# A change to a kernel

A Trainium2 kernel in Tile. Each change is traced through the code before it is run; then its result is given, and at the end why.

## The inputs

From the reference program:

~~~python
D_MODEL = 1024
BATCH = 1
SEQ = 256
DEPTH = 2
DEEPNORM_ALPHA = (2 * DEPTH) ** 0.25
DEEPNORM_BETA = (8 * DEPTH) ** -0.25
LN_EPS = 1e-5
RMS_EPS = 1e-6
NUM_BUCKETS = 32
REL_MAX_DIST = 2048
REL_HEADS = 4
GDN_HEADS = 6
GDN_DK = 128
GDN_DV = 128
GDN_CONV = 4
GDN_CHUNK = 64
GDN_QK = GDN_HEADS * GDN_DK
GDN_V = GDN_HEADS * GDN_DV
SWA_CONFIGS = ((128, 1), (512, 4), (2048, 16))
SWA_GROUPS = len(SWA_CONFIGS)
SWA_HEADS = 4
SWA_HEAD_DIM = 64
SWA_BLOCK = 128
SWA_QKV = SWA_GROUPS * SWA_HEADS * SWA_HEAD_DIM
SWA_OUT = SWA_HEADS * SWA_HEAD_DIM
DIFF_HEADS = 4
DIFF_HEAD_DIM = 64
DIFF_QK = DIFF_HEADS * 2 * DIFF_HEAD_DIM
DIFF_V = DIFF_HEADS * 2 * DIFF_HEAD_DIM
Q_BLOCK = 128
GLA_HEADS = 4
GLA_DK = 64
GLA_DV = 128
GLA_GATE_RANK = 16
GLA_GATE_TAU = 16.0
GLA_CHUNK = 64
GLA_QK = GLA_HEADS * GLA_DK
GLA_V = GLA_HEADS * GLA_DV
D_FF = 2816
FFN_CONV = 3
EVEN_SIZES = (GDN_QK, GDN_QK, GDN_V, GDN_V, GDN_HEADS, GDN_HEADS, SWA_QKV, SWA_QKV, SWA_QKV)
N_MIXERS = 2
def setup_inputs(seed=0):
    out = dict(first_inputs(seed))
    for name, value in second_inputs(seed + 1).items():
        if name != "x":
            out[name + "_2"] = value
    return out
def setup_inputs(seed=0):
    import zlib
    import numpy as np
    out = dict(_drawn_inputs(seed))
    spreads = {}
    factors = {'gdn_norm_w': 3.852,
     'diff_lambda': 3.701,
     'diff_norm_w': 2.851,
     'gla_b_gate': 3.303,
     'gla_norm_w': 3.129,
     'ffn_conv_b': 2.767,
     'ret_gn_g_2': 8.0,
     'router_b_2': 4.097}
    for name, (base, spread) in spreads.items():
        noise = np.random.default_rng([zlib.crc32(name.encode()), seed]).standard_normal(out[name].shape)
        drawn = base * np.exp(spread * noise) if base else spread * noise
        out[name] = jnp.asarray(drawn.astype(out[name].dtype))
    for name, factor in factors.items():
        out[name] = (out[name] * factor).astype(out[name].dtype)
    return out
~~~

## The kernel

This version passes the check below. Parts that the changes do not touch are left out, as marked.

~~~python
import math
from contextlib import ExitStack, contextmanager
from itertools import zip_longest
import numpy as np
import concourse.bass as bass
import concourse.tile as tile
from concourse import mybir
F32 = mybir.dt.float32
F32R = mybir.dt.float32r
I32 = mybir.dt.int32
BF16 = mybir.dt.bfloat16
U8 = mybir.dt.uint8
AF = mybir.ActivationFunctionType
ALU = mybir.AluOpType
AX = mybir.AxisListType
PSUM = bass.MemoryType.PSUM
DRAM = bass.MemoryType.DRAM
P = 128
S = 256
NT = S // P
D = 1024
KD = D // P
D_FF = 2816
NFF = D_FF // P
LN_EPS = 1e-5
RMS_EPS = 1e-6
ALPHA = 4.0 ** 0.25
BIG = 1e30
GDN_H = 6
SWA_H = 4
# ... lines 31 to 36 stand in the diff
LAM_INIT = 0.8 - 0.6 * math.exp(-0.3 * 1)
def _consts():
    f = np.float32
    k = np.arange(P)[:, None]
    i = np.arange(P)[None, :]
    parts = {}
    parts["U"] = (k <= i)
    parts["U16"] = (k <= i) / 16.0
# ... lines 45 to 53 left out
    for g, m in enumerate((
# ... lines 55 to 62 left out
    parts["iota64"] = np.broadcast_to(np.arange(64, dtype=f)[None, :], (P, 64))
# ... lines 64 to 70 left out
    off, cols, pos = {}, [], 0
    for n, a in parts.items():
        a = np.asarray(a, f)
        off[n] = (pos, a.shape[1])
        pos += a.shape[1]
        cols.append(a)
# ... lines 77 to 90 left out
    return cf, off, np.ascontiguousarray(ci).view(np.int32), np.ascontiguousarray(oh)
CF, CFO, CI, OH = _consts()
class Chain:
    def __init__(self, gen, slot, ready=None, done=None):
        self.gen, self.slot, self.ready, self.done = gen, slot, ready, done
class Net:
    AHEAD_L = 5
    AHEAD_S = 2
    def __init__(self, ctx, tc, T, log=None):
        self.ctx, self.tc, self.nc, self.T = ctx, tc, tc.nc, T
        nc = self.nc
        e = ctx.enter_context
# ... lines 103 to 109 stand in the diff
        self.act = e(tc.tile_pool(name="act", bufs=1))
        self.sm = e(tc.tile_pool(name="sm", bufs=4))
        self.pmm = e(tc.tile_pool(name="pmm", bufs=3, space=PSUM))
        self.dram = e(tc.tile_pool(name="dram", bufs=1, space=DRAM))
        self.wq = self.wr = self.lnlast = None
        self.n = 0
        self.flip = 0
        self.defers = []
        self.flags = set()
        self.mhalf = self.const.tile([P, 8], F32, name="mhalf")
        nc.gpsimd.memset(self.mhalf, -0.5)
        self.ones = self.const.tile([P, P], F32, name="ones")
        nc.vector.memset(self.ones, 1.0)
        self.ident = self.const.tile([P, P], F32, name="ident")
        nc.gpsimd.memset(self.ident, 0.0)
        nc.gpsimd.affine_select(
            self.ident, self.ident, pattern=[[-1, P]], compare_op=ALU.not_equal,
            fill=1.0, base=0, channel_multiplier=1,
        )
    @contextmanager
    def segment(self, ny):
        with self.tc.tile_pool(name=self.nm("hl"), bufs=3) as self.hl, \
                self.tc.tile_pool(name=self.nm("yp"), bufs=ny) as self.yp, \
                self.tc.tile_pool(name=self.nm("lp"), bufs=1) as self.lp, ExitStack() as self.xps:
            self.xp = self.xps.enter_context(self.tc.tile_pool(name=self.nm("xp"), bufs=1))
            yield
            if self.rec:
                self.ends.append(len(self.splits))
    def nm(self, s):
        self.n += 1
        return f"{s}_{self.n}"
    def defer(self, fn, ticks=1):
        self.defers.append([ticks, fn])
    def tick(self):
        run = []
        for d in self.defers:
            d[0] -= 1
            if d[0] < 0:
                run.append(d)
# ... lines 149 to 151 left out
    def flush(self):
        while self.defers:
            self.tick()
    def drive(self, filler=None, chains=(), per=1):
        pend, active = list(chains), []
        alive = filler is not None
        def fill(n):
            nonlocal alive
            for _ in range(n):
# ... lines 161 to 168 left out
        while True:
            busy = {c.slot for c in active}
# ... lines 171 to 209 left out
    def bank(self):
        return self.pmm.tile([P, 512], F32, tag="mm", name=self.nm("ps"))
    def psum_phase(self, **tags):
        assert sum(tags.values()) <= 5
        self.pcn = tags
        return self.tc.tile_pool(name=self.nm("pph"), bufs=1, space=PSUM)
    def cb(self, tag):
        return self.pc.tile([P, 512], F32, tag=tag, bufs=self.pcn[tag], name=self.nm("pc"))
    def copy(self, out, in_):
        self.flip ^= 1
        if self.flip:
            self.nc.scalar.activation(out, in_, AF.Copy)
        else:
            self.nc.vector.tensor_copy(out, in_)
    def hilo(self, hi, lo, src):
        self.nc.scalar.activation(hi, src, AF.Copy)
        self.nc.vector.tensor_tensor(lo, src, hi.bitcast(F32), op=ALU.subtract)
    def rsqrt(self, out, v, n):
        self.nc.gpsimd.tensor_tensor(out, v, self.mhalf[:, :n], op=ALU.pow)
    def lnset(self, name="natural_log_exp_and_others"):
        self.tc.keep_in_program_order(self.nc.scalar.preload_act_table_set(name))
    @contextmanager
    def ordered(self, *engines):
# ... lines 233 to 235 left out
        last = {}
        for i in list(bb[n:]):
            if i.engine in engines:
                if i.engine in last:
                    self.tc.add_manual_dep(
                        i, last[i.engine],
                        mybir.DependencyInfo(mybir.DependencyClass.NoSync, mybir.DependencyReason.DATA),
                        reason="ordered")
                last[i.engine] = i.name
    def bcast_row(self, pool, src_row, n, tag):
        nc = self.nc
        t = pool.tile([P, n], F32, tag=tag, name=self.nm("bc"), bufs=1)
        r = self.lp.tile([P, D], F32, tag="row", bufs=1, name=self.nm("row"))
# ... lines 249 to 251 left out
    def cols(self, pool, src, n, m, tag):
        r = self.lp.tile([P, D], F32, tag="row", bufs=1, name=self.nm("cr"))[:, : m * P]
        r = r.rearrange("p (m c) -> p m c", m=m)
        for a, b, sr in src:
            self.nc.gpsimd.dma_start(r[:n, a:b, :], sr)
        return self.cols_of(pool, r, n, m, tag)
    def cols_of(self, pool, r, n, m, tag):
        ps = self.bank()
        o = pool.tile([P, m, n], F32, tag=tag, name=self.nm("cc"), bufs=1)
        for j in range(m):
            self.nc.tensor.transpose(ps[:, j * n : j * n + n], r[:n, j, :], self.ident[:n, :n])
        self.nc.vector.tensor_copy(o.rearrange("p m n -> p (m n)"), ps[:, : m * n])
        return o
    def bcast_dma(self, out, src, q):
        q.dma_start(out, bass.AP(tensor=src.tensor, offset=src.offset, ap=[[0, P], [1, out.shape[1]]]))
    def wload(self, src, shape, ring="w"):
# ... lines 268 to 274 stand in the diff
            self._loads_to(i + self.AHEAD_L)
# ... lines 276 to 283 stand in the diff
            t = pool.tile([P, 2048], F32, tag="w", name=self.nm("w"))
# ... lines 285 to 291 stand in the diff
        return self.ltile[i]
    def wsplit(self, i, cut=lambda v: v):
        j = self.si
        self.si += 1
        if self.rec:
            self.splits.append((i, cut))
        self._splits_to(j if self.rec else j + self.AHEAD_S, j)
        return self.stile.pop(j)
    def _splits_to(self, last, j):
        if not self.rec:
            last = min(last, next(e for e in self.ends if e > j) - 1)
        while self.snext <= last:
            i, cut = self.splits[self.snext]
            self._loads_to(i)
            v = cut(self.ltile[i])
            a, n = v.shape[1], int(np.prod(v.shape[1:]))
            h = self.hl.tile([P, 1024], F32R, tag="wh", name=self.nm("wh"))[:, :n]
            l = self.hl.tile([P, 1024], F32R, tag="wl", name=self.nm("wl"))[:, :n]
            if len(v.shape) == 4:
                s = lambda u: u.rearrange("p (a c b) -> p a c b", a=a, c=v.shape[2])
# ... lines 312 to 314 left out
            if len(v.shape) == 3:
                self.hilo(h, l, v)
            self.stile[self.snext] = (h, l)
# ... lines 318 to 324 left out
    def mm3(self, ps, lh, ll, rh, rl, first, last):
        mm = self.nc.tensor.matmul
        mm(ps, lh, rh, start=first, stop=False)
        mm(ps, lh, rl, start=False, stop=False)
        mm(ps, ll, rh, start=False, stop=last)
    def newxT(self):
        xh = self.xp.tile([P, KD, S], F32R, tag="xh", name=self.nm("xh"))
        xl = self.xp.tile([P, KD, S], F32R, tag="xl", name=self.nm("xl"))
        return xh, xl
    def build_xT(self, xn, cols=None, fill=None):
        nc = self.nc
        xh, xl = self.newxT()
        with self.tc.tile_pool(name=self.nm("bx"), bufs=2) as bp:
            for t in range(NT):
                if fill is not None:
                    self.drive(fill[t])
                for b in range(0, KD, 4):
                    ps = self.bank()
                    for j in range(4):
                        nc.tensor.transpose(ps[:, j * P : j * P + P],
                                            xn[:, t, (b + j) * P : (b + j + 1) * P], self.ident)
                    v = lambda u: u[:, b : b + 4, t * P : t * P + P]
                    lo = nc.vector
                    src = ps.rearrange("p (j c) -> p j c", j=4)
                    if cols is not None:
                        s_ = bp.tile([P, 4, P], F32, tag="bx", name=self.nm("bx"))
                        for j in range(4):
                            self.affine(s_[:, j, :], src[:, j, :], cols, b + j, j % 2)
                        src = s_
# ... lines 354 to 370 left out
        ps = self.bank()[:, :S]
        wh, wl = self.wsplit(piece, cut)
        ps = ps[: wh.shape[2]]
# ... lines 374 to 379 left out
    def projN(self, piece, c, x, post, first=False):
# ... lines 381 to 388 left out
        for k0, t in order:
# ... lines 390 to 414 left out
    def outproj(self, wd, ys, acc, n):
        last = []
# ... lines 417 to 442 left out
    def outproj_ln(self, wd, ys, x, gate=None):
        if gate is not None:
            self.xps.close()
            self.wqs = ExitStack()
            self.wq = self.wqs.enter_context(self.tc.tile_pool(
                name=self.nm("wq"), bufs=NQ, side=bass.opposite_side(self.tc.default_side)))
        with self.tc.tile_pool(name=self.nm("op"), bufs=1) as op, self.psum_phase(acc=4, x=1) as self.pc:
            if gate is not None:
                gate = self.ada_gate(op, gate)
            acc = self.newacc()
# ... lines 453 to 459 left out
        T, q = self.T, self.nc.gpsimd
# ... lines 461 to 467 left out
        ps = self.bank()
# ... lines 469 to 482 left out
    def ln_cols(self, s, i, j, ada=None):
        tt = self.nc.vector.tensor_tensor
# ... lines 485 to 487 left out
        sc, sh = self.adac[:, ada, 8:16], self.adac[:, ada, :8]
# ... lines 489 to 493 left out
    def ln_fix(self, rows, x, s, i, j, c=0, n=D):
        nc = self.nc
        x = x[:, :, c : c + n]
        for m, op in ((0, ALU.mult), (1, ALU.add)):
            src = self.T[("ln_g", "ln_b")[m] + ("", "_2")[s]][i, j : j + 1, c : c + n]
# ... lines 499 to 504 left out
    def ln_sums(self, tmp, x, acc, gate, paced, away):
        nc = self.nc
        V = nc.vector
# ... lines 508 to 522 left out
        def end(t):
# ... lines 524 to 551 left out
    def ln(self, tmp, x, acc, gate=None, end=None, paced=True):
# ... lines 553 to 560 left out
        if end is not None:
            (g, b), out = end
            V, G = nc.vector, nc.gpsimd
            for t, h in ((0, 1), (0, 0), (1, 0), (1, 1)):
                sl = slice(h * 512, h * 512 + 512)
# ... lines 566 to 591 left out
    def silu2(self, out, y, tmp):
        self.nc.scalar.activation(tmp, y, AF.Tanh, scale=0.5)
        self.nc.vector.scalar_tensor_tensor(out, tmp, 1.0, y, op0=ALU.add, op1=ALU.mult)
    def ffn(self, layer, xn, x):
        nc, T = self.nc, self.T
# ... lines 597 to 599 left out
        with self.tc.tile_pool(name=self.nm("ffn"), bufs=2) as fp, self.psum_phase(acc=4, x=1) as self.pc:
            acc = self.newacc()
# ... lines 602 to 604 left out
            cw = fp.tile([P, 4, n2], F32, name="ffcw", bufs=1)
            nc.vector.tensor_copy(cw[:, :, :NFF], ct[:, :, :NFF])
            nc.vector.tensor_scalar(cw[:, :, NFF:], ct[:, :, NFF:], 0.5, None, op0=ALU.mult)
            def unit(f, ws):
                o = (f % 2) * P
                ys = [fp.tile([P, S], F32, tag=f"ffy{s}", name=self.nm("ffy")) for s in range(2)]
# ... lines 611 to 623 left out
            def work():
                pend = []
                for f in range(NFF):
                    if f % 2 == 0:
                        ws = [self.wload(wup[:, :, s, f * P : f * P + 2 * P], [P, KD, 2 * P]) for s in range(2)]
                        wd = self.wload(wdn[:, f : f + 2, :], [P, 2, D])
# ... lines 630 to 639 left out
        nc, T = self.nc, self.T
        rel = self.rel = self.fst.tile([P, SWA_H, 256], F32, name="relT")
        tmp = pool.tile([P, 6, P], F32, tag="spT", name=self.nm("relA"), bufs=1).rearrange("p a b -> p (a b)")
        oh, line = tmp[:32, :384], tmp[:SWA_H, 384:]
# ... lines 644 to 652 left out
        ps = self.bank()
# ... lines 654 to 672 left out
        nc.vector.tensor_reduce(m, sc, axis=AX.X, op=ALU.max, negate=True)
# ... lines 674 to 685 left out
    def even_mixer(self, xn, n_ada=0):
        nc, T, tc = self.nc, self.T, self.tc
# ... lines 688 to 691 left out
        with tc.tile_pool(name="em", bufs=2) as gp, self.psum_phase(c0=2, c1=2, x=1) as self.pc:
# ... lines 693 to 847 left out
        nc, T = self.nc, self.T
# ... lines 849 to 858 left out
        ps = self.bank()
# ... lines 860 to 877 left out
        for _ in range(12):
            yield
        ps = self.bank()
# ... lines 881 to 899 left out
        tt, stt, ts = nc.vector.tensor_tensor, nc.vector.scalar_tensor_tensor, nc.vector.tensor_scalar
        mm = nc.tensor.matmul
        c = gs["c"]
        self.flags.add(("go", h))
        bank = lambda: self.cb(f"c{h % 2}")
        if h % 2 == 0:
            gs["on", h] = (gp.tile([P, NT, 2 * P], F32, tag="gon", name=self.nm("gon")),
                           self.sm.tile([P, NT, 2], F32, tag="goss", name=self.nm("goss")))
        on, ss = gs["on", h - h % 2]
# ... lines 909 to 969 left out
        ps = bank()
# ... lines 971 to 998 left out
        pd = bank()
# ... lines 1000 to 1008 left out
        pd = bank()
# ... lines 1010 to 1015 left out
        po = bank()
# ... lines 1017 to 1043 left out
    def odd_mixer(self, x, xn, n_ada=0):
        nc, T, tc = self.nc, self.T, self.tc
        win = T["w_in_odd"][0].rearrange("(k p) c -> p k c", p=P)
        fl = self.flags
        tt, stt = nc.vector.tensor_tensor, nc.vector.scalar_tensor_tensor
        mm = nc.tensor.matmul
        act = nc.scalar.activation
        with tc.tile_pool(name="om", bufs=2) as op, self.psum_phase(d0=1, d1=1, g=3) as self.pc:
# ... lines 1052 to 1295 left out
        for _ in range(min(n, len(self.adaq))):
# ... lines 1297 to 1327 left out
    def sb_attention(self, x, xn):
        nc, T, tc = self.nc, self.T, self.tc
        win = T["sb_w_in_2"][0].rearrange("(k p) c -> p k c", p=P)
        fl = self.flags
        mm, act = nc.tensor.matmul, nc.scalar.activation
        tt, stt = nc.vector.tensor_tensor, nc.vector.scalar_tensor_tensor
        ys = [None] * 8
        with tc.tile_pool(name="sb", bufs=2) as sp, self.psum_phase(z0=2, z1=2, o=1) as self.pc:
            one = lambda shape, nm: sp.tile(shape, F32, name=nm, bufs=1)
# ... lines 1337 to 1363 left out
            def pair(b):
                zs = [self.cb(f"z{b % 2}") for _ in range(2)]
                for kt in range(2):
                    for e in range(2):
                        sl = slice(e * 64, e * 64 + 64)
# ... lines 1369 to 1393 left out
                po = self.cb("o")
# ... lines 1395 to 1411 left out
    def rot_tables(self, pool):
        nc, T = self.nc, self.T
        ts, stt, act = nc.vector.tensor_scalar, nc.vector.scalar_tensor_tensor, nc.scalar.activation
# ... lines 1415 to 1419 left out
        src = T["positions_2"]
# ... lines 1421 to 1424 left out
        ts(ang, ang, fr, None, op0=ALU.mult)
# ... lines 1426 to 1434 left out
        for nmt, sh in (("rotc", 0.25), ("rots", 0.0)):
# ... lines 1436 to 1446 left out
    def retention(self, x, xn):
        nc, T, tc = self.nc, self.T, self.tc
        win = T["ret_w_in_2"][0].rearrange("(k p) c -> p k c", p=P)
        fl = self.flags
        mm, tt, ts = nc.tensor.matmul, nc.vector.tensor_tensor, nc.vector.tensor_scalar
        ys = [None] * 16
        with tc.tile_pool(name="rt", bufs=2) as rp, self.psum_phase(r=2, o=3) as self.pc:
# ... lines 1454 to 1492 left out
            def pair(hp):
                q, k, v = st[hp, 0], st[hp, 1], st["v", hp]
                pss = [self.cb("r") for _ in range(2)]
                for kt in range(2):
                    for a in range(2):
                        for e in range(2):
                            sl = slice(e * 64, e * 64 + 64)
# ... lines 1500 to 1510 left out
                for e in range(2):
                    po = self.cb("o")
# ... lines 1513 to 1527 left out
                for e in range(2):
                    while ("rg", hp, e) not in fl:
                        yield
                    for t in range(NT):
                        i = 2 * e + t
                        sl = slice(e * 256, e * 256 + 256)
# ... lines 1534 to 1555 left out
    def router(self, mp, hT):
        nc, T = self.nc, self.T
        tt, stt, ts = nc.vector.tensor_tensor, nc.vector.scalar_tensor_tensor, nc.vector.tensor_scalar
        red = nc.vector.tensor_reduce
        mm = nc.tensor.matmul
        E = N_EXP
        new = lambda n, *s: mp.tile([P, NT, *s], F32, tag="r_" + n, name=self.nm("r" + n), bufs=1)
        rw, rb, cst = self.moe_c
        ps = self.bank()
# ... lines 1565 to 1569 left out
        ps = self.bank()
# ... lines 1571 to 1575 left out
        l4, G = lg.rearrange("p t (g c) -> p (t g) c", c=4), NT * 4
        g4 = lambda v: v.rearrange("p (t g) -> p t g", t=NT)
        one = lambda v: v[:, :, None].to_broadcast([P, G, 4])
# ... lines 1579 to 1581 left out
        mx, pr, sm = new("mx", 1), new("pr", E + 8), new("sm", 1)
# ... lines 1583 to 1587 left out
        red(mx, g4(v1), axis=AX.X, op=ALU.max)
        tt(v2, v2, lx, op=ALU.max)
# ... lines 1590 to 1593 left out
        w2, w1 = tile("w2", G), tile("w1", G)
        tt(w2, v2, v1, op=ALU.subtract)
        nc.scalar.activation(w2, w2, AF.Exp)
        rk = cst["rk4"]
        def first(oh, v, m, r, n):
            b4 = lambda u: u[:, :, None].to_broadcast([P, n, 4])
            tt(oh, v, b4(m), op=ALU.is_ge)
            yield
            tt(oh, oh, rk[:, None, :].to_broadcast([P, n, 4]), op=ALU.mult)
            yield
            red(r, oh, axis=AX.X, op=ALU.max)
# ... lines 1605 to 1607 left out
        def groups():
            red(sm, pr[:, :, :E], axis=AX.X, op=ALU.add)
# ... lines 1610 to 1612 left out
            tt(pr[:, :, E:], pr[:, :, E:], bc(sm, 8), op=ALU.mult)
            yield
            tt(gs, pr[:, :, E : E + 4], pr[:, :, E + 4 :], op=ALU.add)
            yield
            red(gm, gs, axis=AX.X, op=ALU.max)
            yield
            yield from first(og, gs, gm, tile("gr", NT), NT)
        def members():
            yield from first(o1, l4, v1, tile("r1", G), G)
            stt(l4, o1, -BIG * 100.0, l4, op0=ALU.mult, op1=ALU.add)
            yield
            yield from first(o2, l4, v2, tile("r2", G), G)
            tt(sel, o1, o2, op=ALU.add)
            yield
        def weights():
            ts(w1, w2, 1.0, None, op0=ALU.add)
# ... lines 1629 to 1634 left out
        o1, o2, sel = tile("o1", G, 4), tile("o2", G, 4), tile("sel", G, 4)
        comb = new("comb", E)
        for _ in zip_longest(members(), groups(), weights()):
            pass
        ob = one(og.rearrange("p t g -> p (t g)"))
        s16 = lambda v: v.rearrange("p (t g) c -> p t (g c)", t=NT)
        c4 = comb.rearrange("p t (g c) -> p (t g) c", c=4)
        sb = tile("sb", NT, E, dt=BF16)
        tt(sb.rearrange("p t (g c) -> p (t g) c", c=4), sel, ob, op=ALU.mult)
        tt(sel, sel, ob, op=ALU.mult)
        tt(o1, o1, one(w1), op=ALU.mult)
        tt(o2, o2, one(w2), op=ALU.mult)
        tt(o1, o1, o2, op=ALU.add)
        tt(c4, o1, ob, op=ALU.mult)
        ps = self.bank()
        mm(ps[:, : 2 * E], cst["Lst16"], sb.rearrange("p t e -> p (t e)"), start=True, stop=False)
        mm(ps[:, E : 2 * E], cst["ones16"], sb[:, 0, :], start=False, stop=True)
        for t in range(NT):
            mm(ps[:, 2 * E : 3 * E], cst["ones16"], sb[:, t, :], start=t == 0, stop=t == 1)
# ... lines 1654 to 1669 stand in the diff
        nc.gpsimd.memset(rw, 0.0)
        nc.gpsimd.dma_start(rw[:, :, :N_EXP], T["router_w_2"].rearrange("(k p) e -> p k e", p=P))
        rb = pool.tile([P, N_EXP], F32, name="rbias")
        src = T["router_b_2"]
        nc.gpsimd.dma_start(rb, bass.AP(tensor=src.tensor, offset=src.offset, ap=[[0, P], [1, N_EXP]]))
        cst = self.cload(pool, "iota64", "rk16", "rk4", "sel16")
        cst.update(self.cload(pool, "Lst"))
        for n, v in (("Lst", cst["Lst"]), ("ones", self.ones)):
            cst[n + "16"] = pool.tile([P, P], BF16, name=n + "16")
            nc.gpsimd.tensor_copy(cst[n + "16"], v)
        self.moe_c = rw, rb, cst
    def moe(self, layer, xn, out=None):
        nc, T, tc = self.nc, self.T, self.tc
        tt, stt, ts = nc.vector.tensor_tensor, nc.vector.scalar_tensor_tensor, nc.vector.tensor_scalar
        mm = nc.tensor.matmul
        ia = 2 * layer + 1
# ... lines 1686 to 1714 stand in the diff
                    ps = self.bank()
                    for j in range(4):
                        nc.tensor.transpose(ps[:, j * P : j * P + P], xn[:, t, (b + j) * P : (b + j + 1) * P],
# ... lines 1718 to 1739 stand in the diff
                            mm(ps[:, k * P : k * P + P], xn[:, t, (4 * a + k) * P : (4 * a + k + 1) * P],
                               pef[:, t, :], start=t == 0, stop=t == 1)
# ... lines 1742 to 1881 stand in the diff
    pass
def network(tc, T, log):
    with ExitStack() as ctx:
        net = Net(ctx, tc, T, log)
        nc = net.nc
        x = net.newx()
        net.lnset("exp_and_others")
        for t in range(NT):
            nc.sync.dma_start(x[:, t, :], T["x"][0][t * P : t * P + P, :])
        with net.segment(8), tc.tile_pool(name="fst", bufs=1) as net.fst:
            ada2 = lambda: [net.ada(n) for n in N_ADA[2:4]]
            for layer in range(2):
                if layer == 0:
                    ys = net.even_mixer(x, N_ADA[0])
                    net.outproj_ln(T["w_out_even"][0], ys, x)
                else:
                    ys = net.odd_mixer(xT, x, N_ADA[1])
                    net.outproj_ln(T["w_out_odd"][0], ys, x)
                xT = net.build_xT(x, net.ln_cols(0, layer, 0), ada2())
                net.ffn(layer, x, xT)
                if layer == 0:
                    xT = net.build_xT(x, net.ln_cols(0, layer, 1), ada2())
        mc = ctx.enter_context(tc.tile_pool(name="mc", bufs=1))
        net.moe_consts(mc)
        with net.segment(8):
            net.drive(net.ada(48))
            xT = net.build_xT(x, net.ln_cols(0, 1, 1, 0))
            ys = net.sb_attention(xT, x)
            net.outproj_ln(T["sb_w_out_2"][0], ys, x, 0)
        net.moe(0, x)
        with net.segment(16):
            xT = net.build_xT(x, net.ln_cols(1, 0, 1, 2))
            ys = net.retention(xT, x)
            net.outproj_ln(T["ret_w_out_2"][0], ys, x, 2)
        net.moe(1, x, T["out"][0].rearrange("(t p) d -> p t d", p=P))
        if net.rec:
            raise _Recorded((net.loads, net.splits, net.ends))
_CONSTS = {"cf": CF, "ci": CI, "oh": OH}
def kernel(**inputs):
# ... lines 1921 to 1923 left out
    def build(log):
        nc = bacc.Bacc("TRN2", target_bir_lowering=False, num_devices=1)
        T = {
            n: nc.dram_tensor(f"in_{n}_dram", a.shape, mybir.dt.from_np(a.dtype), kind="ExternalInput").ap()
            for n, a in arrays.items()
        }
        T["out"] = nc.dram_tensor("out_0_dram", (1, S, D), F32, kind="ExternalOutput").ap()
# ... lines 1931 to 1940 left out
~~~

## The check

Each version is built for the chip and then run in the instruction-level simulator with its race detector on. The run must end, and the outputs must be finite and agree with the reference within bounds. A version can fail by a data race, a semaphore race, a deadlock, NaN or inf, wrong values, a read of memory that it has not written, or a refusal by the build. The simulator fills memory that was never written with NaN and refuses most reads of bytes that still belong to an earlier tile. Tile gives a tile its slot at its first write; tiles of one tag take their slots in the order in which the code first writes them, while other ready work may be reordered; a deadlock over slots is found when the kernel is built.

## Change 1, to the kernel above

~~~diff
--- before.py
+++ after.py
@@ -31,6 +31,7 @@
 GRP = 3
 RET_H = 8
 N_EXP = 16
+NX = 7
 NW, NQ, NR = 6, 8, 4
 N_ADA = (18, 17, 3, 0)
 TP_MID, TP_LO = 0.0019350051879882812, 3.01991598195675e-07
@@ -103,7 +104,7 @@
         self.rec = log is None
         self.loads, self.splits, self.ends = ([], [], []) if log is None else log
         self.li = self.si = self.lnext = self.snext = 0
-        self.ltile, self.stile = {}, {}
+        self.ltile, self.stile, self.dyn = {}, {}, {}
         self.byname = {a.tensor.name: a.tensor for a in T.values()}
         self.const = e(tc.tile_pool(name="const", bufs=1))
         self.wp = e(tc.tile_pool(name="wp", bufs=NW))
@@ -268,7 +269,8 @@
         i = self.li
         self.li += 1
         if self.rec:
-            self.loads.append((src.tensor.name, src.offset, [list(a) for a in src.ap], shape, ring))
+            at = src if isinstance(src, tuple) else (src.tensor.name, src.offset, [list(a) for a in src.ap])
+            self.loads.append((at, shape, ring))
         if self.rec:
             self._loads_to(i)
         else:
@@ -276,8 +278,10 @@
         return i
     def _loads_to(self, i):
         while self.lnext <= min(i, len(self.loads) - 1):
-            name, off, ap, shape, ring = self.loads[self.lnext]
+            src, shape, ring = self.loads[self.lnext]
             if ring == "wq" and self.wq is None or ring == "wr" and self.wr is None:
+                break
+            if src[0] == "dynamic" and src not in self.dyn:
                 break
             n = int(np.prod(shape[1:]))
             pool = {"w": self.wp, "wq": self.wq, "wr": self.wr}[ring]
@@ -285,7 +289,11 @@
             v = t[:, :n]
             if len(shape) == 3:
                 v = v.rearrange("p (a b) -> p a b", a=shape[1])
-            self.nc.sync.dma_start(v, bass.AP(tensor=self.byname[name], offset=off, ap=ap))
+            if src[0] == "dynamic":
+                src = self.dyn[src]()
+            else:
+                src = bass.AP(tensor=self.byname[src[0]], offset=src[1], ap=src[2])
+            self.nc.sync.dma_start(v, src)
             self.ltile[self.lnext] = v
             self.lnext += 1
     def wtile(self, i):
@@ -1654,16 +1662,47 @@
         slot = new("slot", E)
         stt(slot, ps[:, : 2 * E].rearrange("p (t e) -> p t e", t=NT), 1000.0, s16(sel), op0=ALU.add, op1=ALU.mult)
         ts(slot, slot, -1000.0, None, op0=ALU.add)
-        cnt = mp.tile([P, 8], F32, name=self.nm("cnt"), bufs=1, tag="r_cnt")
-        ex8 = mp.tile([P, 3, 8], F32, name=self.nm("ex8"), bufs=1, tag="r_ex8")
-        exi = mp.tile([P, 8], I32, name=self.nm("exi"), bufs=1, tag="r_exi")
-        red(cnt, ps[:, 2 * E : 3 * E].rearrange("p (a b) -> p a b", b=2), axis=AX.X, op=ALU.max)
-        for r in range(3):
-            ts(ex8[:, r, :], cnt, 64.0 * (r + 1), None, op0=ALU.is_gt)
-        tt(ex8[:, 0, :], ex8[:, 0, :], ex8[:, 1, :], op=ALU.add)
-        tt(ex8[:, 0, :], ex8[:, 0, :], ex8[:, 2, :], op=ALU.add)
-        nc.vector.tensor_copy(exi, ex8[:, 0, :])
-        return slot, comb, exi
+        cnt = mp.tile([P, E], F32, name=self.nm("cnt"), bufs=1, tag="r_cnt")
+        nc.vector.tensor_copy(cnt, ps[:, 2 * E : 3 * E])
+        return slot, comb, cnt
+    def extra_units(self, mp, cnt):
+        nc = self.nc
+        E = N_EXP
+        G = nc.vector
+        tt, ts = G.tensor_tensor, G.tensor_scalar
+        io = self.moe_c[2]["iota64"]
+        tile = lambda n, *s, dt=F32: mp.tile([P, *s], dt, tag="u_" + n, name=self.nm("u" + n), bufs=1)
+        x, y, one = tile("x", E), tile("y", E), tile("one", E)
+        ts(x, cnt, 64.0, None, op0=ALU.is_gt)
+        for r in (2, 3):
+            ts(y, cnt, 64.0 * r, None, op0=ALU.is_gt)
+            tt(x, x, y, op=ALU.add)
+        c = [tile("c0", E), tile("c1", E)]
+        G.tensor_copy(c[0], x)
+        s = 1
+        while s < E:
+            G.tensor_copy(c[1][:, :s], c[0][:, :s])
+            tt(c[1][:, s:], c[0][:, s:], c[0][:, : E - s], op=ALU.add)
+            c.reverse()
+            s *= 2
+        c = c[0]
+        b = lambda v: v[:, None, :].to_broadcast([P, NX, E])
+        iu = io[:, :NX, None].to_broadcast([P, NX, E])
+        m, w = tile("m", NX, E), tile("w", NX, E)
+        tt(m, b(c), iu, op=ALU.is_gt)
+        tt(x, c, x, op=ALU.subtract)
+        tt(w, b(x), iu, op=ALU.is_le)
+        tt(m, m, w, op=ALU.mult)
+        off, ex, exi = tile("off", NX), tile("ex", NX + 1), tile("exi", NX + 1, dt=I32)
+        tt(w, m, b(x), op=ALU.mult)
+        nc.vector.tensor_reduce(off, w, axis=AX.X, op=ALU.add)
+        tt(off, off, io[:, :NX], op=ALU.subtract)
+        ts(off, off, 64.0, -64.0, op0=ALU.mult, op1=ALU.add)
+        tt(w, m, b(io[:, :E]), op=ALU.mult)
+        nc.vector.tensor_reduce(ex[:, :NX], w, axis=AX.X, op=ALU.add)
+        G.tensor_copy(ex[:, NX:], c[:, E - 1 :])
+        G.tensor_copy(exi, ex)
+        return m, off, exi
     def moe_consts(self, pool):
         T, nc = self.T, self.nc
         rw = pool.tile([P, KD, 32], F32, name="rw")
@@ -1686,29 +1725,44 @@
         scale, shift = self.adac[:, ia, 8:16], self.adac[:, ia, :8]
         cols = self.ln_cols(1, layer, 0, ia)
         cst = self.moe_c[2]
-        wg = T["moe_w_gate_2"][layer].rearrange("e (k p) f -> e p k f", p=P)
-        wu = T["moe_w_up_2"][layer].rearrange("e (k p) f -> e p k f", p=P)
-        wd = T["moe_w_down_2"][layer].rearrange("e (k p) d -> e p k d", p=P)
+        dram = [T[f"moe_w_{n}_2"][layer] for n in ("gate", "up", "down")]
+        wg, wu, wd = (w.rearrange("e (k p) f -> e p k f", p=P) for w in dram)
         NP = N_EXP // 2
         with self.wqs, tc.tile_pool(name=self.nm("wr"), bufs=NR) as self.wr, \
                 tc.tile_pool(name=self.nm("moe"), bufs=1) as mp, \
                 self.psum_phase(acc=4, x=1) as self.pc:
             pieces, nload, NB = {}, 0, NQ + NW + NR
+            def part(u, m, a):
+                d, n = dram[m], (512, 512, 256)[m]
+                v = d[bass.ds(unit_at(u), 1), a * n : a * n + n, :]
+                return v.rearrange("o (k p) f -> p (o k) f", p=P)
+            def ask(pr, m, e, a):
+                nonlocal nload
+                step, w = (4, 4, 2)[m], (wg, wu, wd)[m]
+                if pr < NP:
+                    src = w[2 * pr + e][:, a * step : a * step + step, :]
+                else:
+                    src = ("dynamic", layer, m, a)
+                    self.dyn[src] = lambda: part(0, m, a)
+                i = self.wload(src, [P, step, w.shape[3]],
+                               ring=("wq" if nload % NB < NQ else "w" if nload % NB < NQ + NW else "wr"))
+                pieces.setdefault((pr, m), []).append(i)
+                nload += 1
             order = [(0, 0)]
             for pr in range(NP):
                 order += [(pr, 1), *([(pr + 1, 0)] if pr < NP - 1 else []), (pr, 2)]
             for pr, m in order:
-                step, w = (4, 4, 2)[m], (wg, wu, wd)[m]
                 for a in range(2):
                     for e in range(2):
-                        i = self.wload(w[2 * pr + e][:, a * step : a * step + step, :], [P, step, w.shape[3]],
-                                       ring=("wq" if nload % NB < NQ else "w" if nload % NB < NQ + NW else "wr"))
-                        pieces.setdefault((pr, m), []).append(i)
-                        nload += 1
-            end = pieces[NP - 1, 2][-1]
-            self._loads_to(pieces[0, 0][0] + NB - 1)
-            follow = lambda pr, m: self._loads_to(min(pieces[pr, m][-1] + NB, end + NW - 1))
-            big = lambda tag, shape, dt=F32, bufs=1: mp.tile(shape, dt, tag=tag, name=self.nm(tag), bufs=bufs)
+                        ask(pr, m, e, a)
+            shared = None
+            def big(tag, shape, dt=F32, bufs=1):
+                if shared is not None and tag in shared:
+                    return shared[tag]
+                t = mp.tile(shape, dt, tag=tag, name=self.nm(tag), bufs=bufs)
+                if shared is not None:
+                    shared[tag] = t
+                return t
             hT = big("y", [P, KD, S])
             for t in range(NT):
                 for b in range(0, KD, 4):
@@ -1718,22 +1772,25 @@
                                             self.ident)
                     for j in range(4):
                         self.affine(hT[:, b + j, t * P : t * P + P], ps[:, j * P : j * P + P], cols, b + j, j % 2)
-            slot, comb, exi = self.router(mp, hT)
+            slot, comb, cnt = self.router(mp, hT)
             io = cst["iota64"]
             acc = self.newacc()
-            vals = [nc.values_load(exi[:1, pr : pr + 1], min_val=0, max_val=3) for pr in range(NP)]
+            extra = {}
+            def unit_at(u):
+                if u not in extra:
+                    extra[u] = nc.values_load(extra["exi"][:1, u : u + 1], engines=[mybir.EngineType.SP],
+                                              min_val=0, max_val=N_EXP - 1)
+                return extra[u]
             fin = list(cols)
-            def gather(pr, xs=None, pt=None, cw=None, r=None):
-                so = slot[:, :, 2 * pr : 2 * pr + 2]
-                if r is not None:
-                    s0, so = so, big("so", [P, NT, 2])
-                    ts(so, s0, -64.0 * (r + 1), None, op0=ALU.add)
+            def gather(so, cb, bufs=2):
+                xs, pt = big("xs", [P, KD, P], bufs=bufs), big("pt", [P, S], F32R, bufs=3)
+                cw = big("cw", [P, 1], bufs=2)
                 pe = big("pe", [P, NT, 2, 64])
                 for t in range(NT):
                     tt(pe[:, t], io[:, None, :].to_broadcast([P, 2, 64]),
                        so[:, t, :, None].to_broadcast([P, 2, 64]), op=ALU.is_equal)
                 pef = pe.rearrange("p t e s -> p t (e s)")
-                for a in range(2 if xs is not None else 0):
+                for a in range(2):
                     ps = self.bank()
                     for k in range(4):
                         for t in range(NT):
@@ -1742,140 +1799,172 @@
                     for k in range(4):
                         self.affine(xs[:, 4 * a + k, :], ps[:, k * P : k * P + P],
                                     fin, 4 * a + k, k % 2)
-                if pt is None:
-                    return
                 ps = self.bank()
+                n = cb.shape[2]
                 for t in range(NT):
-                    mm(ps[:, 256:272], pef[:, t, :], comb[:, t, :], start=t == 0, stop=t == 1)
+                    mm(ps[:, 256 : 256 + n], pef[:, t, :], cb[:, t, :], start=t == 0, stop=t == 1)
                 for t in range(NT):
                     nc.tensor.transpose(ps[:, t * P : t * P + P], pef[:, t, :], self.ident)
                 for e in range(2):
                     sl = slice(64 * e, 64 * e + 64)
-                    ts(cw[sl], ps[sl, 256 + 2 * pr + e : 257 + 2 * pr + e], 0.5, None, op0=ALU.mult)
+                    ts(cw[sl], ps[sl, 256 + e : 257 + e], 0.5, None, op0=ALU.mult)
                 self.copy(pt, ps[:, :S])
-            def up(pr, m, xs, ps, k0=0, k1=KD):
-                wt = [self.wtile(i) for i in pieces[pr, m]]
-                for k in range(k0, k1):
-                    for e in range(2):
-                        mm(ps[64 * e : 64 * e + 64, :], xs[:, k, 64 * e : 64 * e + 64],
-                           wt[2 * (k // 4) + e][:, k % 4, :], start=k == 0, stop=k == KD - 1)
-                return ps
-            def flip(h, hT):
-                ps = self.bank()
-                for f in range(4):
-                    nc.tensor.transpose(ps[:, f * P : f * P + P], h[:, f * P : f * P + P], self.ident)
-                self.copy(hT, ps)
-            def down(pr, hT, hf, ps):
-                wt = [self.wtile(i) for i in pieces[pr, 2]]
-                for f in range(4):
-                    for e in range(2):
-                        mm(ps[64 * e : 64 * e + 64, :], hT[:, f * P + 64 * e : f * P + 64 * e + 64],
-                           wt[2 * (f // 2) + e][:, f % 2, hf * 512 : hf * 512 + 512], start=f == 0, stop=f == 3)
-                return ps
+                return xs, pt, cw
             def weigh(y, pd, cw):
                 nc.scalar.activation(y[:, 0, :], pd, AF.Copy, scale=cw)
                 stt(y[:, 1, :], pd, cw, y[:, 0, :].bitcast(F32), op0=ALU.mult, op1=ALU.subtract)
-            def scatter(pt, ys, hfs=(0, 1), first=False, last=False):
-                for t in range(NT):
-                    for hf, y in zip(hfs, ys):
-                        for v in range(2):
-                            i = mm(acc[t][hf], pt[:, t * P : t * P + P], y[:, v, :],
-                                   start=first and v == 0, stop=last and v == 1)
-                            tc.keep_in_program_order(i)
-            extra = {}
-            def extra_gate(pr, r=0):
-                if r == 0:
-                    extra[pr] = (big("ho", [P, 3, 512], bufs=2), big("po", [P, S], F32R, bufs=2),
-                                 big("cwo", [P, 1], bufs=2), big("xo", [P, KD, P]))
-                ho, po, cwo, xo = extra[pr]
-                with tc.If(vals[pr] > r):
-                    if r < 2:
-                        extra_gate(pr, r + 1)
-                    gather(pr, xo, *((po, cwo) if r == 0 else (None, None)), r=r)
-                    self.silu2(ho[:, r, :], up(pr, 0, xo, self.bank()), ho[:, r, :])
-                if r == 0:
-                    follow(pr, 0)
-            def extra_up(pr, r=0):
-                ho, _, _, xo = extra[pr]
-                with tc.If(vals[pr] > r):
-                    if r > 0:
-                        gather(pr, xo, r=r)
-                    tt(ho[:, r, :], ho[:, r, :], up(pr, 1, xo, self.bank()), op=ALU.mult)
-                    flip(ho[:, r, :], ho[:, r, :])
-                    if r < 2:
-                        extra_up(pr, r + 1)
-                if r == 0:
-                    follow(pr, 1)
-            def extra_down(pr, r=0):
-                ho, po, cwo, _ = extra[pr]
-                with tc.If(vals[pr] > r):
-                    if r > 0:
-                        gather(pr, pt=po, cw=cwo, r=r)
+            class Pair:
+                n = 512
+                def __init__(s, pr):
+                    s.pr = pr
+                def wt(s, m):
+                    return [self.wtile(i) for i in pieces[s.pr, m]]
+                def slots(s):
+                    so = slot[:, :, 2 * s.pr : 2 * s.pr + 2]
+                    return gather(so, comb[:, :, 2 * s.pr : 2 * s.pr + 2])
+                def up(s, m, xs, ps):
+                    wt = s.wt(m)
+                    for k in range(KD):
+                        for e in range(2):
+                            mm(ps[64 * e : 64 * e + 64, :], xs[:, k, 64 * e : 64 * e + 64],
+                               wt[2 * (k // 4) + e][:, k % 4, :], start=k == 0, stop=k == KD - 1)
+                    return ps
+                def down(s, hT, cw):
+                    wt = s.wt(2)
+                    y = big("y", [P, 2, 2, 512], F32R)
                     for hf in range(2):
-                        y = big("yx", [P, 2, 512], F32R)
-                        weigh(y, down(pr, ho[:, r, :], hf, self.bank()), cwo)
-                        scatter(po, [y], (hf,))
-                    if r < 2:
-                        extra_down(pr, r + 1)
-                if r == 0:
-                    follow(pr, 2)
-            def slots(pr):
-                xs, pt, cw = big("xs", [P, KD, P], bufs=2), big("pt", [P, S], F32R, bufs=3), big("cw", [P, 1], bufs=2)
-                gather(pr, xs, pt, cw)
-                return xs, pt, cw
-            def gate(pr, xs):
-                ps = up(pr, 0, xs, self.bank() if pr else self.cb("x"))
-                h = big("h", [P, 512])
+                        ps = self.cb("x") if hf == 0 else self.bank()
+                        for f in range(4):
+                            for e in range(2):
+                                mm(ps[64 * e : 64 * e + 64, :], hT[:, f * P + 64 * e : f * P + 64 * e + 64],
+                                   wt[2 * (f // 2) + e][:, f % 2, hf * 512 : hf * 512 + 512],
+                                   start=f == 0, stop=f == 3)
+                        weigh(y[:, hf], ps, cw)
+                    return y
+                def scatter(s, pt, y, first=False):
+                    for t in range(NT):
+                        for hf in range(2):
+                            for v in range(2):
+                                i = mm(acc[t][hf], pt[:, t * P : t * P + P], y[:, hf, v, :],
+                                       start=first and v == 0, stop=False)
+                                tc.keep_in_program_order(i)
+            class Unit(Pair):
+                n = 256
+                def __init__(s, u, wt=None):
+                    s.u = u
+                    s.wt = wt or (lambda m: [self.wtile(i) for i in pieces[NP, m]])
+                def slots(s):
+                    m, off = extra["m"], extra["off"]
+                    w = big("uw", [P, 2, NT, N_EXP])
+                    so, cb = big("uso", [P, NT, 2]), big("ucb", [P, NT, 2])
+                    b = m[:, s.u : s.u + 1, :].to_broadcast([P, NT, N_EXP])
+                    tt(w[:, 0], slot, b, op=ALU.mult)
+                    tt(w[:, 1], comb, b, op=ALU.mult)
+                    for i, o in enumerate((so, cb)):
+                        nc.vector.tensor_reduce(o[:, :, 0], w[:, i], axis=AX.X, op=ALU.add)
+                    ts(so[:, :, 0], so[:, :, 0], off[:, s.u : s.u + 1], None, op0=ALU.add)
+                    for o in (so, cb):
+                        nc.vector.tensor_copy(o[:, :, 1], o[:, :, 0])
+                    return gather(so, cb)
+                def up(s, m, xs, ps):
+                    wt = s.wt(m)
+                    for k in range(KD):
+                        for e in range(2):
+                            mm(ps[64 * e : 64 * e + 64, :256], xs[:, k, 64 * e : 64 * e + 64],
+                               wt[k // 4][:, k % 4, 256 * e : 256 * e + 256], start=k == 0, stop=k == KD - 1)
+                    return ps[:, :256]
+                def down(s, hT, cw):
+                    wt = s.wt(2)
+                    y = big("yu", [P, 2, 512], F32R, bufs=2)
+                    ps = self.cb("x")
+                    for f in range(4):
+                        for e in range(2):
+                            c = (f % 2) * P + 64 * (f // 2)
+                            mm(ps[64 * e : 64 * e + 64, :], hT[:, c : c + 64],
+                               wt[f // 2][:, f % 2, e * 512 : e * 512 + 512], start=f == 0, stop=f == 3)
+                    weigh(y, ps, cw)
+                    return y
+                def scatter(s, pt, y, last=False):
+                    for t in range(NT):
+                        for hf in range(2):
+                            sl = slice(64 * hf, 64 * hf + 64)
+                            for v in range(2):
+                                i = mm(acc[t][hf], pt[sl, t * P : t * P + P], y[sl, v, :],
+                                       start=False, stop=last and v == 1)
+                                tc.keep_in_program_order(i)
+            def gate(it, xs, ps):
+                ps = it.up(0, xs, ps)
+                h = big("h", [P, 512])[:, : it.n]
                 self.silu2(h, ps, h)
                 return h
-            xs, pt, cw = slots(0)
-            h = gate(0, xs)
-            extra_gate(0)
+            def flip(h):
+                n = h.shape[1]
+                ps = self.bank()
+                for f in range(n // P):
+                    nc.tensor.transpose(ps[:, f * P : f * P + P], h[:, f * P : f * P + P], self.ident)
+                hT = big("hT", [P, 512])[:, :n]
+                self.copy(hT, ps[:, :n])
+                return hT
+            def more(u):
+                with tc.If(extra["n"] > u):
+                    wt = {}
+                    for m in range(3):
+                        wt[m] = []
+                        for a in range(2):
+                            k = (4, 4, 2)[m]
+                            if ("w", m, a) not in shared:
+                                ring = self.wr if m < 2 else self.wq
+                                shared["w", m, a] = ring.tile([P, 2048], F32, tag="w", name=self.nm("wx"))
+                            v = shared["w", m, a].rearrange("p (a b) -> p a b", a=k)
+                            nc.sync.dma_start(v, part(u, m, a))
+                            wt[m].append(v)
+                    it = Unit(u, wt.get)
+                    xs, pt, cw = it.slots()
+                    h = gate(it, xs, self.bank())
+                    tt(h, h, it.up(1, xs, self.bank()), op=ALU.mult)
+                    it.scatter(pt, it.down(flip(h), cw))
+                    if u < NX - 1:
+                        more(u + 1)
+            its = [Pair(pr) for pr in range(NP)] + [Unit(0)]
+            cur = its[0].slots()
+            h = gate(its[0], cur[0], self.cb("x"))
             back = None
-            for pr in range(NP):
-                last = pr == NP - 1
-                ps = up(pr, 1, xs, self.cb("x") if pr else self.bank(), 0, 4)
-                if pr > 0:
-                    extra_down(pr - 1)
-                up(pr, 1, xs, ps, 4)
+            for n, it in enumerate(its):
+                last = n == NP
+                xs, pt, cw = cur
+                ps = it.up(1, xs, self.cb("x") if n else self.bank())
+                if n == NP - 2:
+                    extra["m"], extra["off"], extra["exi"] = self.extra_units(mp, cnt)
+                    for m in range(3):
+                        for a in range(2):
+                            ask(NP, m, 0, a)
                 tt(h, h, ps, op=ALU.mult)
                 if not last:
-                    nxt = slots(pr + 1)
-                if pr == 0:
+                    cur = its[n + 1].slots()
+                if n == 0:
                     for hf in range(2):
                         self.ln_fix(big("yx", [P, 2, 512]), xn, 1, layer, 0, hf * 512, 512)
                     fin[:] = scale, shift
-                if pr > 1:
-                    scatter(*back)
-                extra_up(pr)
-                hT = big("hT", [P, 512])
-                flip(h, hT)
+                if n > 0:
+                    back[0].scatter(*back[1:], **({"first": True} if n == 1 else {}))
+                hT = flip(h)
                 if not last:
-                    h = gate(pr + 1, nxt[0])
+                    h = gate(its[n + 1], cur[0], self.bank())
                 else:
                     tail, grow = (self.wq.tile([P, 2048], F32, tag="w", name=self.nm("tail")) for _ in range(2))
                     tail = tail.rearrange("p (t c) -> p t c", t=NT)
                     self.ada_gate_to(grow, ia)
-                y = big("y", [P, 2, 2, 512], F32R)
-                ys = y[:, 0], y[:, 1]
-                pd = down(pr, hT, 0, self.cb("x"))
-                weigh(ys[0], pd, cw)
-                if not last:
-                    extra_gate(pr + 1)
-                pd = down(pr, hT, 1, self.bank())
-                weigh(ys[1], pd, cw)
-                if pr == 0:
-                    scatter(pt, ys, first=True)
-                back = pt, ys
-                if not last:
-                    xs, pt, cw = nxt
+                back = it, pt, it.down(hT, cw)
             if out is not None:
-                gb = [big("xs", [P, D], bufs=2) for _ in range(2)]
+                gb = [big("gb", [P, D], bufs=2) for _ in range(2)]
                 for m in range(2):
                     nc.sync.dma_start(gb[m][:1], T[("ln_g_2", "ln_b_2")[m]][layer, 1:2, :])
                     nc.gpsimd.partition_broadcast(gb[m], gb[m][:1], channels=P)
-            extra_down(NP - 1)
-            scatter(*back, last=True)
+            extra["n"] = nc.values_load(extra["exi"][:1, NX : NX + 1], min_val=0, max_val=NX)
+            shared = {}
+            more(1)
+            shared = None
+            back[0].scatter(*back[1:], last=True)
             self.ln(tail, xn, acc, grow[:, :D], None if out is None else (gb, out), paced=False)
         self.wq = self.wr = None
 class _Recorded(Exception):
~~~

### Trace

**Step 1. Hunks in order.**
- `NX = 7`: the ceiling on overflow units.
- `self.dyn`: a dict from a dynamic source key to a builder of the address pattern.
- `wload`/`_loads_to`: a log entry becomes `(at, shape, ring)`; a `"dynamic"` entry stops the loader until its key is registered.
- `router`: returns `cnt` [P,16] in place of `exi`.
- `extra_units`: new VectorE work on `u_*` tiles, giving `m`, `off`, `exi`.
- `moe` head: `part`, `ask`, and a `big` with a `shared` cache; `follow` is removed.
- `gather`: takes `so`, `cb`; makes `xs`, `pt`, `cw`.
- `Pair`, `Unit`, `more`: the eight pairs, one static unit, then six nested conditional units. The `big` tags added are `yu`, `uw`, `uso`, `ucb`, `gb`; those gone are `ho`, `po`, `cwo`, `xo`, `so`.

**Step 2. Is seven units enough?**
There are 256 tokens with two experts each, so 512 assignments. An expert with k extra units needs at least 64k+1 tokens. Eight extra units spread over j experts need 512+j tokens, above 512. Seven need 448+j, which is possible. `Unit(0)` plus `more(1)` to `more(6)` makes seven, and `max_val=NX` holds.

**Step 3. Does `extra_units` number the units rightly?**
Take counts 200 for expert 2 and 70 for expert 5. Then `x` is 2 and 1 (200 exceeds 64, 128 and 192, so 2 must be corrected to 3): `x`=3 at 2 and 1 at 5. The scan runs s=1,2,4,8. Each trip writes all of `c[1]` (`[:, :s]` copied, `[:, s:]` added) and swaps, so no column is left unwritten. Inclusive sums are 3 from expert 2 and 4 from expert 5; exclusive `x` is 0 and 3.

For u=2, `m` is 1 only at expert 2, and `off` is (0-2)*64-64 = -192, the third overflow block. For u=3, expert 5 gives (3-3)*64-64 = -64. `ex[:, 7]` takes c[15]=4. All eight columns of `ex` are written before `G.tensor_copy(exi, ex)`. With no overflow, `m` is 0, `off` at u=0 is -64, the slot sum is 0, and -64 matches no iota value: unit 0 loads expert 0 and contributes zero. Tile `one` is never read.

**Step 4. Can the loader stall or hand out the wrong piece?**
The pairs give 24 groups of 4, pieces 0 to 95. In replay the last `wload` calls `_loads_to(100)`; entry 96 is dynamic and unregistered, so it breaks there. At n=6, `ask(NP, ...)` registers a key and then calls `wload`, so 96 loads and 97 stops until its own key. Keys carry layer, m and a, so none collide; `m` and `a` are function arguments, so the lambdas keep their values. `exi` is made on the line just above, before `unit_at(0)` reads it. After 101, entries up to 106 follow.

Does `follow`'s removal lose loads? In replay every `wload` already reached i+5, which equals `end + NW - 1`; `follow` had nothing left to issue.

**Step 5. Do the ring slots come free?**
nload mod 18 puts 96 and 97 in `wq`, and 98 to 101 in `w`. The `w` predecessors 80 to 83 are group (7,0), read by `gate(its[7])` at n=6. Entries 102 to 106, assuming they ride ring `w`, take the slots of 84, 85 (group (6,2), read at n=6) and 98 to 100 (read by unit 0 at n=8). Every release precedes the conditionals.

In `wr` the last four are 86 to 89, from (6,2) and (7,1), finished by n=8; `more` takes four. In `wq` the last eight are 90 to 97; `grow`, two weight tiles and `tail` need four of those slots, and 90 to 93, pair 7's, are all read by the end of n=7. The body of `ada_gate_to` is left out. No wait cycle appears.

**Step 6. Is `part` a legal source of matching shape?**
For gate it is one expert, 512 rows, 512 columns, arranged as [128, 4, 512], like `[P, step, 512]`. For down, 256 rows give [128, 2, 1024]. `(o k)` joins a size-one dimension. The dynamic index is loaded on SP, which issues the DMA. Inside `more(u)`, `unit_at(u)` is first called within its own `tc.If` and used only there.

**Step 7. Does `Unit` compute the same product?**
Both columns of `so` are equal, so the 64 slots are duplicated in columns 0-63 and 64-127 of `xs`. `up` puts F 0-255 on partitions 0-63 and F 256-511 on 64-127. `flip` makes two transposes; the column block at 128*(f%2)+64*(f//2) holds F block f: f=0→0, 1→128, 2→64, 3→192. `c` in `down` equals that, and `wt[f//2][:, f%2]` is rows 128f onward. The output is D half e on partitions 64e. `cw` reads columns 256 and 257, both filled since `cb` has two columns. For a pair, `comb[:, :, 2*pr : 2*pr+2]` gives the expert's own column.

**Step 8. Do the 64-row scatters collide in PSUM?**
`mm(acc[t][hf], pt[sl, ...], y[sl, v, :])` uses rows 0-63 for hf=0 and 64-127 for hf=1. The Trainium skill's PSUM page warns that different row tiles must not write one bank at the same time. Here each half has its own bank: `acc[t][0]` gets only row tile 0 or the full array, `acc[t][1]` only row tile 64 or the full array. The hazard is avoided by the index `hf` appearing in both `acc[t][hf]` and `sl`.

Flags: `first` is set at n=1 with pair 0, before any other accumulation; `stop` is set on unit 0's final scatter, after `more(1)`. The start bits of each bank are therefore cleared once, as the same page requires.

**Step 9. Are tiles overwritten while live?**
At trip n, `pt` of n-1, n and n+1 are live: three buffers. `cw` of n and n+1: two. `y` of pair n-1 is scattered before `down(n)` rewrites the single `y`. Of the tiles counted here, only unit 0's `pt` and `yu` stay live after the loop; `more` takes one further `pt` and one further `yu` (bufs 3 and 2) and reuses them through `shared`. `cb("x")` in `more` is read by `weigh` before the next nested unit needs it. `fin` changes after `its[1].slots()`, and `ln_fix` stands there too, so later gathers see fixed `xn` with `scale, shift`.

**Step 10. Space.**
Removed: `ho` 12288, `po` 2048, `xo` 4096, about 18432 bytes. Added: `yu` 8192, `gb` 8192 and, at 32-byte rounding, about 1632 for the unit tiles (`m` and `w` 448 each, `uw` 256), near 18016. With 128-byte rounding on both sides, about 19072 against 19200. The pool does not grow.

**Step 11. Weighing.**
No fault was followed to a failure. Remaining doubt lies in the builder's handling of the `(o k)` regrouping over a dynamic slice, and of six nested conditionals. The riskiest new access is the row-tiled scatter into `acc`, closed by `sl = slice(64 * hf, 64 * hf + 64)` paired with `acc[t][hf]`. The forecast is that the version passes.

Verdict before the run: it passes the check (chance of passing: 80 in 100).

### Result

The version passed the check.

## Why change 1 passed

A near version deadlocked:

~~~text
DeadlockException: Deadlock detected!
Tile pt_2237_12721 (needed by I-12687, BassTileConditionalBlock from kernel.py::1902) is waiting for a slot of tag 'pt' of pool 'moe_1942' (bufs=3); only 1 of that tag's slots is held (by pt_2205_12519), but this control-flow block can't start until as many are free as its body uses.
Tile w_2409_13744 (needed by I-13745, InstDMACopy from kernel.py::296) is waiting for a slot of tag 'w' of pool 'wp' (bufs=6); all of that tag's slots are held by w_2181_12381, w_2182_12383, w_2183_12385, w_2184_12387, w_2185_12389, w_2402_13657.
If the tiles on a line above must be live at the same time, raise bufs= for their tag or give some of them another tag.
[cut]
~~~

From that version to this one:

~~~diff
--- before.py
+++ after.py
@@ -1756,5 +1756,12 @@
                     for e in range(2):
                         ask(pr, m, e, a)
-            big = lambda tag, shape, dt=F32, bufs=1: mp.tile(shape, dt, tag=tag, name=self.nm(tag), bufs=bufs)
+            shared = None
+            def big(tag, shape, dt=F32, bufs=1):
+                if shared is not None and tag in shared:
+                    return shared[tag]
+                t = mp.tile(shape, dt, tag=tag, name=self.nm(tag), bufs=bufs)
+                if shared is not None:
+                    shared[tag] = t
+                return t
             hT = big("y", [P, KD, S])
             for t in range(NT):
@@ -1869,5 +1876,5 @@
                 def down(s, hT, cw):
                     wt = s.wt(2)
-                    y = big("yu", [P, 2, 512], F32R)
+                    y = big("yu", [P, 2, 512], F32R, bufs=2)
                     ps = self.cb("x")
                     for f in range(4):
@@ -1903,9 +1910,11 @@
                     wt = {}
                     for m in range(3):
-                        sh = [P, (4, 4, 2)[m], (512, 512, 1024)[m]]
                         wt[m] = []
                         for a in range(2):
-                            t = self.wr.tile([P, 2048], F32, tag="w", name=self.nm("wx"))
-                            v = t.rearrange("p (a b) -> p a b", a=sh[1])
+                            k = (4, 4, 2)[m]
+                            if ("w", m, a) not in shared:
+                                ring = self.wr if m < 2 else self.wq
+                                shared["w", m, a] = ring.tile([P, 2048], F32, tag="w", name=self.nm("wx"))
+                            v = shared["w", m, a].rearrange("p (a b) -> p a b", a=k)
                             nc.sync.dma_start(v, part(u, m, a))
                             wt[m].append(v)
@@ -1953,5 +1962,7 @@
                     nc.gpsimd.partition_broadcast(gb[m], gb[m][:1], channels=P)
             extra["n"] = nc.values_load(extra["exi"][:1, NX : NX + 1], min_val=0, max_val=NX)
+            shared = {}
             more(1)
+            shared = None
             back[0].scatter(*back[1:], last=True)
             self.ln(tail, xn, acc, grow[:, :D], None if out is None else (gb, out), paced=False)
~~~

Slots for the nested conditionals were the weakest place. `more(1)` runs while unit 0's `pt` and `yu` stay live, because `back[0].scatter(*back[1:], last=True)` comes after it.

The rule comes from the message: for a tag whose held tiles the body does not use, as with `pt`, a control-flow block cannot start until as many slots of the tag are free as its body uses. In the near version each of the six nested units made its own `pt`, inside one outer block. With `bufs=3` and `pt_2205_12519` held, two were free: the block waited on unit 0's tile, whose last read stands after the block. How uses beyond `bufs` are counted is not printed.

Here `shared = {}` before `more(1)` makes `big` return one `pt` for all six units, so one free slot is enough. By the same rule the near version's single `yu`, held by unit 0, would block too (not named in the printed lines, not run); `bufs=2` leaves one free.

The near version also asked `wr`, with `NR` = 4, for six `"w"` tiles per unit; now four come from `wr`, two from `wq`, reused through `shared`. The message's `wp` line is likely a consequence: later loads waiting behind the stuck block.

The trace in hindsight. Step 9 decided it: one `pt` and one `yu` stay held, and `more` takes one more of each, "bufs 3 and 2", through `shared`. It counts the right tiles but does not state the whole-block rule that makes the sharing necessary. Step 5 adds the rings: four `wr` tiles, and `grow`, two weight tiles and `tail` in `wq`. Step 5 rested partly on the left-out body of `ada_gate_to` and on an assumed ring for entries 102 to 106. The pass settles step 11's doubts about building the `(o k)` regrouping and the six nested conditionals; it settles nothing about the chip.

To carry over. When a change nests conditional blocks that allocate tiles, count, for each tag with a tile that the body does not use and that is still held for a read after the block, the slots the whole outer body uses, and compare that with `bufs` less those held tiles.
